# A change to a kernel

A Trainium2 kernel in raw Bass. Each change is traced through the code before it is run; then its result is given, and at the end why.

## The inputs

From the reference program:

~~~python
D_MODEL = 1024
BATCH = 1
SEQ = 512
DEPTH = 2
GRID_W = 64
D_MIX = D_MODEL
ATTN_WIDTH = D_MIX // 2
SSD_WIDTH = D_MIX - ATTN_WIDTH
HEAD_DIM = 64
N_Q_HEADS = ATTN_WIDTH // HEAD_DIM
N_KV_HEADS = 2
KV_WIDTH = N_KV_HEADS * HEAD_DIM
Q_BLOCK = 128
ROPE_THETA = 10000.0
ROPE_AXIS_DIM = HEAD_DIM // 2
SSD_HEAD_DIM = 64
SSD_HEADS = SSD_WIDTH // SSD_HEAD_DIM
SSD_GROUPS = 2
D_STATE = 128
D_CONV = 5
CONV_PAD = D_CONV // 2
CHUNK = 128
CONV_CH = SSD_WIDTH + 2 * SSD_GROUPS * D_STATE
DT_MIN = 0.001
DT_MAX = 0.1
D_IN_PROJ = ATTN_WIDTH + 2 * KV_WIDTH + SSD_WIDTH + CONV_CH + 2 * SSD_HEADS
D_FF = -(-8 * D_MODEL // (3 * 256)) * 256
EPS = 1e-6
CTX_LEN = 256
RMS_EPS = 1e-6
N_MOD = 6
SHORT_W = 3
HY_WIDTH = 512
HY_EMB = 33
HY_FF = 64
HY_FAST = 0.3
HY_SLOW = 1.5
HY_TARGET = 1e-2
HY_SHIFT = 0.05
ML_HEADS = 4
ML_HEAD_DIM = 128
ML_WIDTH = ML_HEADS * ML_HEAD_DIM
ML_CHUNK = 64
IN0_COLS = 3 * HY_WIDTH + 4 * ML_WIDTH + 4 * ML_HEADS
MLA_HEADS = 8
MLA_NOPE = 128
def setup_inputs(seed=0):
    out = dict(first_inputs(seed))
    for name, value in second_inputs(seed + 1).items():
        if name != "x":
            out[name + "_2"] = value
    return out
def setup_inputs(seed=0):
    import zlib
    import numpy as np
    out = dict(_drawn_inputs(seed))
    spreads = {}
    factors = {'q_norm_w': 8.0,
     'k_norm_w': 8.0,
     'conv_b': 3.528,
     'ssd_norm_w': 3.073,
     'norm_ffn_w': 3.036,
     'final_norm_w': 2.734,
     'ctx_2': 2.999,
     'ada_b_0_2': 2.719,
     'norm_mix_0_2': 8.0,
     'norm_ffn_0_2': 31.701,
     'hy_conv_b_2': 8.0,
     'hy_fb1_2': 8.0,
     'hy_fb2_2': 8.0,
     'hy_freq_2': 8.0,
     'ml_norm_g_2': 200.0,
     'ffn_conv_b_0_2': 49.492,
     'ada_b_1_2': 3.098,
     'norm_mix_1_2': 38.583,
     'norm_ffn_1_2': 48.178,
     'mla_q_norm_2': 47.778,
     'mla_kv_norm_2': 59.402,
     'ffn_conv_b_1_2': 64.0,
     'final_norm_2': 24.664,
     'ml_conv_w_2': 8.0,
     'ml_gate_b_2': 3.432}
    for name, (base, spread) in spreads.items():
        noise = np.random.default_rng([zlib.crc32(name.encode()), seed]).standard_normal(out[name].shape)
        drawn = base * np.exp(spread * noise) if base else spread * noise
        out[name] = jnp.asarray(drawn.astype(out[name].dtype))
    for name, factor in factors.items():
        out[name] = (out[name] * factor).astype(out[name].dtype)
    return out
~~~

## The kernel

This version passes the check below. Parts that the changes do not touch are left out, as marked.

~~~python
from contextlib import ExitStack, contextmanager
from itertools import count
import numpy as np
import concourse.bass as bass
from concourse import mybir
F32 = mybir.dt.float32
F32R = mybir.dt.float32r
ALU = mybir.AluOpType
ACT = mybir.ActivationFunctionType
AX = mybir.AxisListType
P = 128
D = 1024
KT = D // P
# ... lines 14 to 16 left out
LT = SEQ // P
FF = 2816
FT = FF // P
# ... lines 20 to 24 left out
SEGS = [(0, CTX), (CTX, SEQ)]
# ... lines 26 to 32 left out
    first = FIRST_SEMAPHORE
# ... lines 34 to 38 left out
class Chain:
    def __init__(self, eng, sem):
        self.eng, self.sem, self.n = eng, sem, 0
    def step(self, ins):
        self.n += 1
        ins.then_inc(self.sem, 1)
        self.eng.wait_ge(self.sem, self.n)
class Ring:
    def __init__(self, nc, ctx, tiles):
# ... lines 48 to 51 left out
        self.arrived = [ctx.enter_context(nc.semaphore("weights_arrived_even", num=100)),
                        ctx.enter_context(nc.semaphore("weights_arrived_odd", num=101))]
# ... lines 54 to 63 left out
    def high(self, act, n):
        if n < len(self.tiles):
            w = self.cols(n)
            act.wait_ge(self.arrived[n % 2], 16 * (n // 2 + 1))
            if n >= 2:
                act.wait_ge(self.product, n - 1)
            act.activation(self.hi[:, n % 2, 0:w], self.raw[:, n % 2, 0:w], ACT.Copy).then_inc(self.high_ready, 1)
# ... lines 71 to 76 left out
    def products(self, pe, n, outs, pairs, before=None):
# ... lines 78 to 89 left out
class Modulation:
    def __init__(self, nc, ctx, weights, out, place):
# ... lines 92 to 95 left out
        self.arrived = [ctx.enter_context(nc.semaphore("ada_even", num=105)),
                        ctx.enter_context(nc.semaphore("ada_odd", num=106))]
        self.used = ctx.enter_context(nc.semaphore("ada_used", num=107))
        self.ready = ctx.enter_context(nc.semaphore("conditions_ready", num=108))
        self.loads = self.computed = 0
        self.first = {}
# ... lines 102 to 108 left out
    def compute(self, dve):
# ... lines 110 to 113 left out
        if a < self.tiles:
# ... lines 115 to 119 left out
            dve.tensor_tensor_reduce(out=self.tile[:, a % 2], in0=self.tile[:, a % 2], in1=self.cond[:, 1], scale=1.0,
                                     scalar=0.0, op0=ALU.mult, op1=ALU.add,
                                     accum_out=self.out[:, a, 1:2]).then_inc(self.used, 1)
class ShiftRows:
# ... lines 124 to 140 left out
    def compute(self, dve):
        a, self.computed = self.computed, self.computed + 1
        if 0 <= a < self.n:
# ... lines 144 to 146 left out
            dve.tensor_tensor_reduce(out=self.prod[:], in0=self.tile[:, a % 2], in1=self.row[:], scale=1.0, scalar=0.0,
                                     op0=ALU.mult, op1=ALU.add, accum_out=self.cols[:, a:a + 1]).then_inc(used, 1)
# ... lines 149 to 186 left out
    def __init__(self, nc, K, R, place, M=None, mix=()):
        self.nc, self.K, self.R, self.place, self.M = nc, K, R, place, M
        self.mix = dict.fromkeys(mix)
        self.counts = dict.fromkeys(SIGNALS, 0)
        self.first = R.at
# ... lines 192 to 209 left out
    def slot(self, t, a, w):
        return self.banks[:, 2 * (t % 3):2 * (t % 3) + 2].rearrange("p b c -> p (b c)")[:, a:a + w]
# ... lines 212 to 252 left out
class Norm:
    def __init__(self, Z, segs, after):
        self.Z, self.segs, self.after = Z, segs, after
# ... lines 256 to 260 left out
        self.before = 0
    def use(self, tiles):
        self.before = tiles
    def sums(self, pe):
        Z, S = self.Z, self.Z.K["squares"][:, self.span]
# ... lines 266 to 277 left out
    def invert(self, dve):
# ... lines 279 to 281 left out
        dve.reciprocal(cols, cols).then_inc(Z.rstd_ready, 1)
# ... lines 283 to 319 left out
class Enter(Stage):
# ... lines 321 to 326 left out
    def scalar(self, act):
        Z, H, S = self.Z, self.H, self.Z.K["squares"]
# ... lines 329 to 339 left out
    def vector(self, dve):
        Z, H, S = self.Z, self.H, self.Z.K["squares"][:, self.span]
# ... lines 342 to 354 left out
class Residual(Stage):
# ... lines 356 to 359 left out
        self.scaled, self.H, self.squares, self.after, self.kept, self.ada = scaled, H, squares, after, kept, ada
        self.twice = twice
        self.first, self.t0 = Z.take_tiles(tiles)
# ... lines 363 to 379 left out
    def square(self, act, j):
        out = self.sq[:, j % 2] if j else self.total
        if self.twice:
            act.activation(out[:, 0:TOK], self.x[:, j], ACT.Square)
            return act.activation(out[:, TOK:TOK + SEQ], self.x[:, j, LAT], ACT.Square,
                                  scale=self.twice.weight[:, j:j + 1])
# ... lines 386 to 421 left out
    def vector(self, dve):
        Z, H = self.Z, self.H
        def follow(j):
# ... lines 425 to 430 left out
            if self.squares and j:
                S = self.total
# ... lines 433 to 466 left out
class Up(Stage):
    def __init__(self, Z, f0, H, hid, norm=None, h_base=None, conv=None, ada=False, rows=None):
        self.rows = rows
        self.Z, self.f0, self.H, self.hid, self.norm, self.h_base, self.conv, self.ada = Z, f0, H, hid, norm, h_base, conv, ada
        self.first, self.t0 = Z.take_tiles(2 * HALF)
# ... lines 472 to 539 left out
    def vector(self, dve):
        Z, K = self.Z, self.Z.K
        pieces = self.H.pieces
        def low(i):
            dve.wait_ge(Z.hidden_hi, self.hi0 + i + 1)
            dve.tensor_tensor(self.hid[1][:, i, 0:self.total], self.ht[:, i % 2, 0:self.total],
                              self.hid[0][:, i, 0:self.total].bitcast(F32), ALU.subtract).then_inc(Z.hidden_split, 1)
# ... lines 547 to 571 left out
        def convolved(i):
# ... lines 573 to 578 left out
            scale = lambda p: K["rstd"][:, self.H.tokens[p][0]:self.H.tokens[p][0] + self.H.tokens[p][1]]
# ... lines 580 to 645 left out
        self.first, self.t0 = Z.take_tiles(len(kinds))
# ... lines 647 to 719 left out
        Z, K, H = self.Z, self.Z.K, self.H
# ... lines 721 to 777 left out
class Twice:
# ... lines 779 to 785 left out
        self.after = after
# ... lines 787 to 789 left out
        self.before = tiles
# ... lines 791 to 808 left out
        act.activation(self.cols(6, 10), self.cols(6, 10), ACT.Sqrt, scale=1.0 / D,
                       bias=Z.K["eps"]).then_inc(Z.root_ready, 1)
    def invert(self, dve):
        Z = self.Z
        dve.wait_ge(Z.root_ready, self.root0 + 1)
        dve.reciprocal(self.cols(0, 6), self.cols(0, 6)).then_inc(Z.rstd_ready, 1)
# ... lines 815 to 819 left out
        dve.reciprocal(self.cols(6, 10), self.cols(6, 10)).then_inc(Z.fine_mean, 1)
# ... lines 821 to 885 left out
class Plain(Stage):
    def __init__(self, Z, tiles, rhs, form, high, low, rest=None, paired=None, also=None, after=None, home=None):
        self.also, self.after, self.home = also, after, home
        self.Z, self.n, self.rhs, self.form = Z, tiles, rhs, form
        self.pair, self.rest, self.paired = (high, low), rest, tiles if paired is None else paired
        self.first, self.t0 = Z.take_tiles(tiles)
# ... lines 892 to 903 left out
    def scalar(self, act):
# ... lines 905 to 907 left out
        for j in range(self.n):
# ... lines 909 to 912 left out
            if self.also and j == 8:
                act.wait_ge(Z.mix["values_in"], 16)
                act.activation(self.also.high[:], self.also.w[:], ACT.Copy).then_inc(Z.mix["values_hi"], 1)
# ... lines 916 to 932 left out
class Latents:
# ... lines 934 to 940 left out
        self.rows = Z.K["squares"]
# ... lines 942 to 955 left out
        Z, on = self.Z, self.Z.mix
# ... lines 957 to 973 left out
    def scalar(self, act, j):
        Z, on = self.Z, self.Z.mix
        if j < self.KV + self.Q:
            act.wait_ge(Z.drained, self.out0 + j + 1)
            if j >= self.KV:
                n = j - self.KV
                act.activation(self.q[0][:, n], self.tokens(j), ACT.Copy,
                               scale=self.q_gain[:, n:n + 1]).then_inc(on["q_hi"], 1)
# ... lines 982 to 999 left out
    def vector(self, dve, j):
        Z, on = self.Z, self.Z.mix
# ... lines 1002 to 1006 left out
        if j == 2:
            dve.wait_ge(on["latent_root"], 1)
            dve.reciprocal(self.kv_cols, self.kv_cols).then_inc(on["latent_inverted"], 1)
# ... lines 1010 to 1019 left out
        if j == 5:
            dve.wait_ge(on["latent_root"], 2)
            dve.reciprocal(self.q_cols, self.q_cols).then_inc(on["latent_inverted"], 1)
# ... lines 1023 to 1026 left out
        self.Z, self.w, self.high, self.low, self.source, self.after = Z, w, high, low, source, after
# ... lines 1028 to 1030 left out
class Values(Stage):
# ... lines 1032 to 1044 left out
        Z, on, H = self.Z, self.Z.mix, self.latents.kv
# ... lines 1046 to 1067 left out
    def scalar(self, act):
        on, W = self.Z.mix, self.weights
        def high(n):
            act.wait_ge(on["rope_turned"], n + 1)
            if n == 0:
                last = act.activation(self.keys_hi, self.keys, ACT.Copy)
            else:
                for m, r in enumerate(self.ROWS):
                    last = act.activation(self.stacked[r, 2 * n - 2 + m], self.queries[r, n - 1], ACT.Copy)
            last.then_inc(on["rope_hi"], 1)
# ... lines 1078 to 1084 left out
    def vector(self, dve):
        Z, on = self.Z, self.Z.mix
        chain = Chain(dve, on["rope_step"])
        def low(n):
            dve.wait_ge(on["rope_hi"], n + 1)
            if n == 0:
                dve.tensor_tensor(self.keys_lo, self.keys, self.keys_hi.bitcast(F32),
                                  ALU.subtract).then_inc(on["rope_lo"], 1)
                return
            for m, r in enumerate(self.ROWS):
                last = dve.tensor_tensor(self.stacked[self.ROWS[1 - m], 2 * n - 2 + m], self.queries[r, n - 1],
                                         self.stacked[r, 2 * n - 2 + m].bitcast(F32), ALU.subtract)
            last.then_inc(on["rope_lo"], 1)
# ... lines 1098 to 1107 left out
def attention(nc, K, heads, keys, scale, score_parts, values, vrows, out, probs_at, turned_at):
# ... lines 1109 to 1111 left out
    with ExitStack() as ctx:
        pr = nc.alloc_sbuf_tensor_at(unique("probs"), [P, 2, keys], F32, offset=probs_at)
        sm = nc.alloc_sbuf_tensor_at(unique("rows"), [P, 2, 4], F32, offset=probs_at + 2 * keys * ROW)
        pt = nc.alloc_sbuf_tensor_at(unique("probs_t"), [P, 2, kt, SEQ], F32, offset=turned_at)
        ps = ctx.enter_context(nc.psum_tensor(unique("scores"), [P, 2, nb, 512], F32))
        pT = ctx.enter_context(nc.psum_tensor(unique("turned"), [P, nb, 4, P], F32))
        po = ctx.enter_context(nc.psum_tensor(unique("mixed"), [P, 2, 512], F32))
        NQ = 4 * heads
        with stage(nc, "scores_ready", "max_ready", "exp_done", "probs_ready", "turned", "turned_copied",
# ... lines 1121 to 1190 left out
            def _(act):
                def copy(n):
# ... lines 1193 to 1197 left out
                    for b in range(nb):
                        c0, c1 = 4 * b, min(4 * b + 4, kt)
                        last = act.activation(pt[:, h % 2, c0:c1, q0:q0 + P], pT[:, b, 0:c1 - c0], ACT.Copy)
                    last.then_inc(turned_copied, 1)
                def high(h):
                    row = 64 * (h % 2) if vrows == 64 else 0
                    act.wait_ge(mixed_ready, h + 1)
                    act.activation(out(h)[0], po[row:row + vrows, h % 2], ACT.Copy).then_inc(mixed_hi, 1)
                for n in range(NQ):
# ... lines 1207 to 1211 left out
                    act.activation(dst, src, ACT.Exp, bias=sm[:, n % 2, 1:2], scale=scale[:, n % 4:n % 4 + 1],
                                   accum_out=sm[:, n % 2, 2:3]).then_inc(exp_done, 1)
                    if n:
                        copy(n - 1)
                    if n % 4 == 1 and n > 4:
                        high(n // 4 - 1)
                copy(NQ - 1)
                high(heads - 1)
# ... lines 1220 to 1225 left out
        at, n, s = min(due, key=lambda d: d[:2])
        due[due.index((at, n, s))] = (next(s, None), n, s)
IN_TILES = ["k", "q0", "q1", "q2", "q3", "v", "dt", "x0", "x1", "x2", "x3", "b0", "b1", "c0", "c1", "z0", "z1", "z2", "z3"]
# ... lines 1229 to 1241 stand in the diff
              "diag_exp": 8, "weights": 8, "scaled_c": 8, "y": 8, "skipped": 8, "gated": 4, "mix_squares": 4,
              "mix_sums": 1, "roots": 1, "inverses": 1, "spreads": 2, "finished": 4, "fine_hi": 4, "fine_lo": 4}
    def __init__(self, Z, c, layer, H, norm, h_base):
        self.Z, self.c, self.layer, self.H, self.norm, self.h_base = Z, c, layer, H, norm, h_base
        self.first, self.t0 = Z.take_tiles(len(IN_TILES))
        self.pace, self.lag, self.free = 1.2, 1.0, 22
        self.on = Z.mix
        norm.use(self.t0)
        at = [0]
        def buf(name, shape, dtype=F32, offset=None):
            size = int(np.prod(shape[1:])) * ROW
            if offset is None:
                offset = at[0]
                at[0] += -(-size // LINE) * LINE
            b = Z.buffer(name, shape, offset, dtype)
            b_at[name] = offset
            return b
# ... lines 1259 to 1262 left out
        self.att_lo = buf("attention_lo", [P, 4, SEQ], F32R)
        self.att_hi = buf("attention_hi", [P, 4, SEQ], F32R, b_at["qkv"] + SEQ * ROW)
# ... lines 1265 to 1269 left out
        self.S = buf("states", [P, 2, 3, SEQ])
        self.bt = buf("b_tokens", [P, 2, LT, P])
        self.sc = buf("bc_scores", [P, 2, LT, P])
# ... lines 1273 to 1280 stand in the diff
        self.sq4 = buf("first_squares", [P, 2, SEQ], F32, b_at["turned_tile"])
        self.rc = buf("head_scales", [P, 40])
        self.sm = buf("softmax_cols", [P, 4, 4])
# ... lines 1284 to 1303 left out
    def wait(self, eng, name, n):
        eng.wait_ge(self.on[name], self.COUNTS[name] * self.layer + n)
# ... lines 1306 to 1309 left out
    def bank(self, n):
        return self.Z.banks[:, n]
# ... lines 1312 to 1315 left out
    def ready(self, pe, k):
        if k < 4:
            self.wait(pe, "out_lo", 4 * k + 4)
# ... lines 1319 to 1338 left out
        Z, on, R = self.Z, self.on, self.Z.R
# ... lines 1340 to 1364 left out
        Z, on, R, c = self.Z, self.on, self.Z.R, self.c
# ... lines 1366 to 1392 left out
        Z, on, R, K = self.Z, self.on, self.Z.R, self.Z.K
# ... lines 1394 to 1433 left out
    def rope_scalar(self, act):
        Z, on, K = self.Z, self.on, self.Z.K
        pn = self.bank(7)
        for i in range(5):
# ... lines 1438 to 1442 left out
            if i == 0:
                yield -3.6
                self.wait(act, "head_sums", 1)
                act.activation(self.rc[:, 0:8], pn[:, 0:8], ACT.Sqrt, scale=1.0 / 64,
                               bias=K["eps"]).then_inc(on["k_root"], 1)
        yield 0.1
        self.wait(act, "head_sums", 5)
# ... lines 1450 to 1456 stand in the diff
            yield (-2.3, -1.95, -1.1, -0.1, 0.9)[i]
            self.wait(act, "roped", i + 1)
            t2 = self.t2[:, i % 2]
            if i:
                last = act.activation(self.att_hi[:, i - 1], t2, ACT.Copy)
            else:
                for m, r in enumerate(self.HEADS):
                    last = act.activation(self.keys_hi[r, m], t2[r], ACT.Copy)
            last.then_inc(self.on["pair_hi"], 1)
    def rope_tensor(self, pe):
        Z, on, K = self.Z, self.on, self.Z.K
        heads = K["ones64"].rearrange("p (h c) -> p h c", h=2)[:, :, 0]
        def swap(i):
            if i == 0:
                self.wait(pe, "k_normed", 1)
            else:
                pe.wait_ge(Z.evacuated, self.t0 + i + 1)
# ... lines 1474 to 1480 stand in the diff
            yield i - 5 + 1.2 + (0.2 if i == 0 else 0)
            self.wait(pe, "k_squared", i + 1)
            if i == 1:
# ... lines 1484 to 1488 left out
            if i == 0:
                yield -3.3
                self.wait(pe, "k_inverted", 1)
                for t in range(LT):
                    for m in range(2):
                        mm = pe.matmul(self.bank(BANK_TURNED)[64 * m:64 * m + 64, t * P:(t + 1) * P],
                                       self.rc[:, 2 * t + m:2 * t + m + 1].broadcast_to([P, 64]), K["ident"],
# ... lines 1496 to 1501 left out
        for t in range(LT):
            mm = pe.transpose(self.bank(BANK_OUT)[:, t * P:(t + 1) * P], self.qkv[:, 5, t * P:(t + 1) * P], K["ident"])
        mm.then_inc(on["v_turned"], 1)
    def rope_vector(self, dve):
        Z, on, K, c = self.Z, self.on, self.Z.K, self.c
        gain = [c("k_norm_w", self.layer), c("q_norm_w", self.layer)]
        step = self.chain(dve, "rope_step")
        def low(i):
            self.wait(dve, "pair_hi", i + 1)
            t2 = self.t2[:, i % 2]
            if i:
                last = dve.tensor_tensor(self.att_lo[:, i - 1], t2, self.att_hi[:, i - 1].bitcast(F32), ALU.subtract)
            else:
                zero = self.HEADS[1]
                dve.tensor_scalar(self.keys_lo[0][zero], K["rope_cos"][zero], 0.0, None, ALU.mult)
                for m, r in enumerate(self.HEADS):
                    last = dve.tensor_tensor(self.keys_lo[m][r], t2[r], self.keys_hi[r, m].bitcast(F32), ALU.subtract)
            last.then_inc(on["pair_lo"], 1)
        yield -5.4
# ... lines 1521 to 1526 stand in the diff
                                     ident[:, 64 + 32 * d:72 + 32 * d], ALU.add)
        step.step(last)
        for x in (self.keys_hi[:, 0], self.keys_hi[:, 1], self.keys_lo[1][:]):
            last = dve.tensor_scalar(x, K["rope_cos"], 0.0, None, ALU.mult)
        step.step(last)
        for i in range(5):
            x = self.qkv[:, i]
            if i == 0:
                yield -3.5
                self.wait(dve, "k_root", 1)
                dve.reciprocal(self.rc[:, 0:8], self.rc[:, 0:8]).then_inc(on["k_inverted"], 1)
                yield -3.1
                self.wait(dve, "k_spread", 1)
                dve.tensor_tensor(x, x, self.bank(BANK_TURNED), ALU.mult).then_inc(on["k_normed"], 1)
# ... lines 1541 to 1546 left out
            self.wait(dve, "swapped", i + 1)
            if i >= 2:
                self.wait(dve, "pair_lo", i - 1)
            if i:
                self.wait(dve, "k_squared", i + 1)
            step.step(dve.scalar_tensor_tensor(x, x, g, K["rope_cos"], ALU.mult, ALU.mult))
            step.step(dve.tensor_tensor(self.t2[:, i % 2], self.bank(BANK_SCORES + i % 2), K["rope_sin"], ALU.mult))
            t2 = self.t2[:, i % 2]
            dve.tensor_tensor(t2, x, t2, ALU.add).then_inc(on["roped"], 1)
            if i:
                low(i - 1)
        low(4)
        yield 0.6
        self.wait(dve, "q_root", 1)
        dve.reciprocal(self.rc[:, 8:40], self.rc[:, 8:40]).then_inc(on["q_inverted"], 1)
    def slot(self, n):
        n -= self.free
        if n < -2:
            return self.pace * (n + self.free) + self.lag + 0.5
        if n < 0:
            return self.head(0) + (-0.05, 0.1)[n + 2]
        if n < 8:
            return self.head(n) + 0.5
        return self.head(8) + 0.5 + self.pace * (n - 8)
    def beside(self, n):
        return self.free <= n < self.free + 8
    def follows(self, n, early, late):
        if self.beside(n):
            return self.head(n - self.free + 1) + late
# ... lines 1576 to 1581 stand in the diff
    def attention_tensor(self, pe):
        on, K = self.on, self.Z.K
        def scores(n):
            m, q = n // 8, slice((n // 2) % 4 * P, (n // 2) % 4 * P + P)
            if n >= 2:
                self.wait(pe, "exp", n - 1)
            else:
                self.wait(pe, "pair_lo", 5)
            out, hi, lo = self.bank(BANK_SCORES + n % 2), self.keys_hi[:, n % 2], self.keys_lo[n % 2][:]
            pe.matmul(out, self.att_hi[:, m, q], hi, start=True, stop=False)
            pe.matmul(out, self.att_hi[:, m, q], lo, start=False, stop=False)
            pe.matmul(out, self.att_lo[:, m, q], hi, start=False, stop=True).then_inc(on["scores"], 1)
        def turn(n):
            self.wait(pe, "exp", n + 1)
# ... lines 1596 to 1599 left out
            for t in range(LT):
                mm = pe.transpose(self.bank(BANK_TURNED)[:, t * P:(t + 1) * P], self.probs[:, n % 2, t * P:(t + 1) * P],
                                  K["ident"])
# ... lines 1603 to 1622 stand in the diff
        scores(1)
        for n in range(STEPS):
            yield self.slot(n)
            if n + 2 < STEPS:
                scores(n + 2)
# ... lines 1628 to 1640 stand in the diff
            self.wait(act, "max", n + 1)
# ... lines 1642 to 1648 stand in the diff
                self.wait(act, "mixed", n - 1)
            act.activation(self.pt[:, n % 2], self.bank(BANK_TURNED).rearrange("p (t c) -> p t c", t=LT),
# ... lines 1651 to 1659 stand in the diff
            exp(n)
        for n in range(STEPS):
            if self.beside(n):
                yield self.slot(n) + 0.4
                copy(n)
            yield self.follows(n, 0.3, 0.4)
            if n + 2 < STEPS:
                exp(n + 2)
# ... lines 1668 to 1679 stand in the diff
            s = self.sm[:, n % 4]
# ... lines 1681 to 1706 stand in the diff
            top(n)
        for n in range(STEPS):
# ... lines 1709 to 1725 stand in the diff
    def ssd_tensor(self, pe):
        Z, on, K = self.Z, self.on, self.Z.K
        yield 2.4
        pe.wait_ge(Z.evacuated, self.t0 + 7)
        self.wait(pe, "q_root", 1)
        o = self.bank(BANK_AUX)
        for t in range(LT):
            mm = pe.transpose(o[:, 16 * t:16 * t + 16], self.sq[0:16, t * P:(t + 1) * P], K["ident"][0:16, 0:16])
# ... lines 1734 to 1745 left out
        o = self.bank(BANK_AUX)
# ... lines 1747 to 1751 left out
        for t in range(LT):
# ... lines 1753 to 1756 left out
            for m in range(4):
                mm = pe.transpose(self.bank(BANK_AUX)[:, m * P:(m + 1) * P], self.conv[:, m, t * P:(t + 1) * P], K["ident"])
# ... lines 1759 to 1826 left out
        on, K = self.on, self.Z.K
# ... lines 1828 to 1848 left out
    def ssd_scalar(self, act):
        Z, on, K = self.Z, self.on, self.Z.K
# ... lines 1851 to 1853 left out
        act.activation(self.dta[:], self.dta[:], ACT.Exp, scale=-1.0).then_inc(on["dt_log"], 1)
# ... lines 1855 to 1863 left out
        act.activation(self.rows[0:64], self.bank(BANK_AUX)[0:64], ACT.Copy).then_inc(on["rows_hi"], 1)
# ... lines 1865 to 1874 left out
        for i in range(2):
            yield 22.25 + 0.5 * i
            self.wait(act, "aux_ready", 11 + i)
            act.activation(self.S[:, i, 2 * i], self.bank(BANK_AUX), ACT.Copy).then_inc(on["aux_free"], 1)
# ... lines 1879 to 1895 left out
        on, K = self.on, self.Z.K
# ... lines 1897 to 1911 left out
    def ssd_vector(self, dve):
        Z, on, K, c = self.Z, self.on, self.Z.K, self.c
        step = self.chain(dve, "dt_step")
# ... lines 1915 to 1944 left out
        for i in range(2, 6):
# ... lines 1946 to 1950 left out
            dve.tensor_tensor(at, at, self.bank(BANK_AUX), ALU.add).then_inc(on["aux_free"], 1)
# ... lines 1952 to 1978 left out
    def norm_vector(self, dve):
        on, c = self.on, self.c
# ... lines 1981 to 1987 left out
        dve.reciprocal(self.ncols[:], self.ncols[:]).then_inc(on["inverses"], 1)
# ... lines 1989 to 2001 left out
    def ssd_pool(self, pool):
        on, K = self.on, self.Z.K
        masks = K["masks"].unsqueeze(2).broadcast_to([P, 2, LT, P])
        def weighted(i):
            d, t = STATES[i]
            by = self.wdec[:, 0, t, 8 * d:8 * d + 8].unsqueeze(2).broadcast_to([P, 8, 64])
            if i == 0:
                self.wait(pool, "aux_free", 1)
                self.wait(pool, "roped", 5)
# ... lines 2011 to 2053 left out
class Gates:
# ... lines 2055 to 2068 left out
        Z, on = self.Z, self.Z.mix
# ... lines 2070 to 2076 left out
    def scalar(self, act, j):
        Z, on = self.Z, self.Z.mix
        if j == self.AT + 1:
            act.wait_ge(on["gates_abs"], 1)
            act.activation(self.u, self.u, ACT.Exp, scale=-1.0).then_inc(on["gates_exp"], 1)
            act.wait_ge(on["gates_exp"], 1)
            act.activation(self.u, self.u, ACT.Ln, bias=1.0).then_inc(on["gates_log"], 1)
        if j == self.AT + 8:
            act.wait_ge(on["gate_cols"], 1)
            act.activation(self.emcol, Z.spread_ps[:, 1, 0:384].rearrange("p (t r) -> p t r", t=6), ACT.Exp,
                           scale=-1.0).then_inc(on["gate_cols_copied"], 1)
    def scans(self, dve, out, d0, d1, op0, op1):
        for rows, a, e, start in ((slice(0, 32), 0, TOK, 0.0), (slice(32, 64), CTX - 1, None, 0.0),
                                  (slice(32, 64), TOK - 1, CTX - 1, out[32:64, 0:1])):
# ... lines 2091 to 2093 left out
        Z, on = self.Z, self.Z.mix
# ... lines 2095 to 2114 left out
class Cells(Stage):
# ... lines 2116 to 2120 left out
    RUNS = [(h, d) for h in range(4) for d in range(2)]
    STEPS = [(h, d, j) for h, d in RUNS for j in ((0, 1, 5, 4, 3, 2), (1, 0, 5, 4, 3, 2))[d]]
# ... lines 2123 to 2129 left out
        def buf(name, shape, dtype=F32):
            b = Z.buffer(name, shape, at[0], dtype)
            at[0] += -(-int(np.prod(shape[1:])) * ROW // LINE) * LINE
            return b
        self.S = buf("scores", [P, 6, TOK])
        self.Pw = buf("weights_st", [P, 2, TOK])
        self.Dc = buf("decays", [P, 2, TOK])
        self.vt = buf("v_tokens", [P, 6, 4, P + 1])
# ... lines 2138 to 2146 left out
    def bank(self, t):
        n = 2 * (t % 3)
        return self.Z.banks[:, n:n + 2]
# ... lines 2150 to 2178 left out
        Z, on, K, qk = self.Z, self.Z.mix, self.Z.K, self.qk
# ... lines 2180 to 2256 left out
    def scalar(self, act):
        Z, on, K = self.Z, self.Z.mix, self.Z.K
        Mb, S, Dc = self.Mb, self.S, self.Dc
# ... lines 2260 to 2267 left out
        def copy_scores(h, tile):
            for n in range(self.PER_HEAD * h, self.PER_HEAD * (h + 1)):
# ... lines 2270 to 2276 left out
                act.activation(S[:, j, a:a + w], self.bank(self.last - 2)[:, n % 2, 0:w], ACT.Copy,
                               scale=P ** -0.5).then_inc(on["cell_scores_copied"], 1)
# ... lines 2279 to 2317 left out
        act.activation(self.sq[:, 3], self.sq[:, 3], ACT.Sqrt, scale=1.0 / P, bias=K["eps"]).then_inc(on["cell_root"], 1)
    def ended(self, h):
        return 1 + 9 * (h + 1)
    def vector(self, dve):
        Z, on, K = self.Z, self.Z.mix, self.Z.K
        Mb, S, Dc, Pw, dn, vt, hy = self.Mb, self.S, self.Dc, self.Pw, self.dn, self.vt, self.hy
# ... lines 2324 to 2383 left out
        def inverse(n, heads):
            dve.wait_ge(on["cell_root"], n)
            dve.reciprocal(self.sq[:, heads], self.sq[:, heads]).then_inc(on["cell_inverse"], 1)
# ... lines 2387 to 2415 left out
def hyena(nc, K, c, hy, dram, mixed, high, low, base, end, early):
    HALVES_OF = [(0, CTX), (CTX, SEQ)]
    ORDER = [(1, 0), (1, 1), (0, 0)]
    with ExitStack() as ctx:
# ... lines 2420 to 2436 left out
        I = [sb("ctx_idft", [P, 2, 1, 2, P])]
# ... lines 2438 to 2447 left out
        u, r, first = (over(name, [64, TOK], ab_at + n * TOK * ROW)
                       for n, name in enumerate(("angle", "turns", "first_hidden")))
# ... lines 2450 to 2453 left out
        pt = ctx.enter_context(nc.psum_tensor(unique("hyena_ps"), [P, 4, 2, 512], F32))
        with stage(nc, "mlp_in", "decay_in", "inverse_in", "mlp_ready", "mlp_read", "angle_ready",
# ... lines 2456 to 2469 left out
            def _(pe):
# ... lines 2471 to 2475 left out
                def half(slot, p, seg, k, data, ready):
                    S = 1 + seg
# ... lines 2478 to 2534 left out
                def back(out, seg, m, k, data):
                    a, L2 = HALVES_OF[seg][0], HALVES_OF[seg][1] // 2
                    for p in range(2):
                        if k == 0:
                            pe.matmul(out[:, p * L2:(p + 1) * L2], turns_by[:, m],
                                      hy[:, 8 + m, a + p:a + p + 2 * L2 - 1:2], start=p == 0 or not seg, stop=False)
                        for q in range(2):
                            mm = pe.matmul(out[:, p * L2:(p + 1) * L2], data[:, p, q, m * P:(m + 1) * P],
                                           I[seg][:, q, k, p], start=False, stop=k == seg and q == 1 and (p == 1 or not seg))
                    return mm
# ... lines 2545 to 2558 left out
                for m in range(4):
                    back(long(m), 1, m, 1, cg[1]).then_inc(y_ready, 1)
# ... lines 2561 to 2567 left out
            def _(act):
# ... lines 2569 to 2571 left out
                def odds(n, slot):
# ... lines 2573 to 2575 left out
                    act.activation(odd[n % 2], pt[:, slot], ACT.Copy).then_inc(odd_copied, 1)
                sine(0, first[:])
                for m in range(4):
                    act.activation(turns_by[:, m], K["ident"], ACT.Copy,
                                   scale=c("hy_bias")[:, m:m + 1]).then_inc(bias_turned, 1)
# ... lines 2581 to 2585 left out
                act.activation(last_row[:, 1, 0:1], hid[:, CTX:CTX + 1], ACT.Copy,
                               scale=-1.0).then_inc(columns_ready, 1)
# ... lines 2588 to 2590 left out
                for m in range(4, 8):
                    act.activation(high[:, m - 4], mixed[:, m], ACT.Copy).then_inc(left_hi, 1)
# ... lines 2593 to 2595 left out
                for n, (seg, m) in enumerate(LEAVES):
                    act.wait_ge(left, n + 1)
                    act.activation(by_parity(high[:, 4 + m], seg), parts(made[n % 2], seg), ACT.Copy).then_inc(left_hi, 1)
            @block.vector
            def _(dve):
# ... lines 2601 to 2619 left out
                def combine(n, slot, out):
# ... lines 2621 to 2623 left out
                    dve.tensor_tensor(out[:, 1], pt[:, slot], odd[n % 2], ALU.subtract).then_inc(even_read, 1)
# ... lines 2625 to 2644 left out
                def rest(n):
                    seg, m = LEAVES[n]
                    dve.wait_ge(left_hi, 4 + n + 1)
                    dve.tensor_tensor(by_parity(low[0][:, m], seg), parts(made[n % 2], seg),
                                      by_parity(high[:, 4 + m], seg).bitcast(F32), ALU.subtract).then_inc(left_lo, 1)
# ... lines 2650 to 2684 left out
        self.nc, self.K = nc, K
# ... lines 2686 to 2688 left out
        first = 4 * TOK * ROW
# ... lines 2690 to 2692 left out
        self.vt = at("v_tokens", [P, 6, D], first)
# ... lines 2694 to 2718 left out
        own, both = form_of(SEGS[1:]), form_of(SEGS)
# ... lines 2720 to 2737 left out
ROW = 4
# ... lines 2739 to 2766 left out
    def line(self, nc, K, R, high, M=None, mix=()):
# ... lines 2768 to 2789 left out
BOTH = dict(tokens=SEGS, columns=WIDE, padded=PSEG, v=[1, 0], extra=2)
# ... lines 2791 to 2809 left out
        Z, K, ins, X = self.Z, self.Z.K, self.ins, self.X
# ... lines 2811 to 2840 left out
        Z.M.first[first] = self.n
# ... lines 2842 to 2866 left out
def build(nc, ins, places, out, stop=None):
    K = {"stop": stop}
    with ExitStack() as ctx:
        def sb(name, shape):
            return ctx.enter_context(nc.sbuf_tensor(name, shape, F32))
        K["x_at"] = (nc.sbuf_base + PHASE - 1) // PHASE * PHASE
        X = ctx.enter_context(nc.sbuf_tensor("x", [P, KT, TOK], F32, align_bytes=PHASE))
# ... lines 2874 to 2892 left out
        kept = nc.dram_tensor("x_kept", (P, KT, TOK), F32).ap()
# ... lines 2894 to 2900 left out
        high = 2 * KT * SEQ * ROW
# ... lines 2902 to 2912 left out
        for layer in range(2):
# ... lines 2914 to 2916 left out
            mixed = Residual(Z, KT, mix.operand, X, latent, H=H, squares=True, after=mix.ready)
# ... lines 2918 to 2960 left out
        def mixed_pairs(k):
            low = mixed_lo[:, k] if k < 4 else cells_lo[:, k - 4]
# ... lines 2963 to 2967 left out
        mixed = Residual(Z, KT, mixed_pairs, X, SEGS, vec(0, 2, BOTH["v"]), H=H, squares=True, kept=kept,
# ... lines 2969 to 2982 left out
        mixed = Residual(Z, KT, form_of(latent).operand(Hm), X, latent, vec(1, 2, [0]), H=H, squares=True, kept=kept,
# ... lines 2984 to 3006 left out
def constants():
# ... lines 3008 to 3020 left out
    inv = 10000.0 ** (-np.arange(0, 32, 2) / 32.0)
# ... lines 3022 to 3028 left out
    for seg, (_, L) in enumerate(SEGS):
# ... lines 3030 to 3036 left out
        S = L // (2 * P)
# ... lines 3038 to 3047 left out
def lay_out(i):
    a = constants()
    vec = {}
    on = on_partitions
# ... lines 3052 to 3054 left out
    for n in range(2):
# ... lines 3056 to 3074 left out
        if n == 1:
            rows = up.T.reshape(2, FT, P, D)
# ... lines 3077 to 3122 left out
def kernel(**inputs):
# ... lines 3124 to 3127 left out
    ins = {name: nc.dram_tensor(f"in_{name}", a.shape, F32, kind="ExternalInput").ap()
# ... lines 3129 to 3135 left out
~~~

## The check

Each version is built for the chip and then run in the instruction-level simulator with its race detector on. The run must end, and the outputs must be finite and agree with the reference within bounds. A version can fail by a data race, a semaphore race, a deadlock, NaN or inf, wrong values, a read of memory that it has not written, or a refusal by the build. The simulator fills memory that was never written with NaN and refuses most reads of bytes that still belong to an earlier tile.

## Change 1, to the kernel above

~~~diff
--- before.py
+++ after.py
@@ -1229,13 +1229,13 @@
 FIRST_CONV, FIRST_Z = IN_TILES.index("x0"), IN_TILES.index("z0")
 STEPS = 32
 STATES = [(0, 0), (1, 3), (0, 1), (1, 2), (0, 2), (1, 1)]
-BANK_SCORES, BANK_TURNED, BANK_OUT, BANK_BACK, BANK_AUX = 2, 4, 5, 6, 7
+BANK_SCORES, BANK_TURNED, BANK_OUT, BANK_AUX = 2, 4, 5, 7
 class FirstMix(Stage):
     HEADS = [slice(0, 64), slice(64, P)]
     COUNTS = {"k_squared": 5, "head_sums": 5, "k_root": 1, "k_inverted": 1, "k_spread": 1, "k_normed": 1, "q_root": 1,
-              "q_inverted": 1, "swapped": 5, "roped": 5, "rope_step": 15, "pair_hi": 5, "pair_lo": 5, "v_turned": 1, "v_copied": 1,
+              "q_inverted": 1, "swapped": 5, "roped": 5, "rope_step": 16, "pair_hi": 5, "pair_lo": 5, "v_turned": 1, "v_copied": 1,
               "scores": STEPS, "max": STEPS, "max_step": STEPS, "exp": STEPS, "turned": STEPS, "turned_copied": STEPS,
-              "mixed": STEPS, "sum_inverted": STEPS, "token_rows": STEPS, "out_turned": 16, "out_hi": 16, "out_lo": 16,
+              "mixed": STEPS, "sum_inverted": 16, "token_rows": 16, "out_hi": 16, "out_lo": 16,
               "pads": 1, "first_tap": 8, "tap": 24, "conv_done": 8, "conv_silu": 2, "z_silu": 1, "dt_abs": 1, "dt_turned": 1,
               "dt_log": 3, "dt_step": 3, "dt_ready": 1, "rows_hi": 1, "rows_lo": 1, "aux_ready": 16, "aux_free": 16,
               "state_weights": 6, "state_scaled": 4, "decays": 8, "decayed": 8, "masked": 8, "diag": 8,
@@ -1273,8 +1273,9 @@
         self.rows = buf("sum_rows", [P, SEQ], F32R)
         self.probs = buf("probs", [P, 2, SEQ])
         self.pt = buf("probs_t", [P, 2, LT, P])
-        self.vt = buf("v_tokens", [P, LT, P])
-        self.ot = buf("out_tokens", [P, 4, P])
+        self.vt = buf("v_tokens", [P, LT, 3 * 64])
+        self.ot = buf("out_rows", [P, 2, P])
+        self.inv = buf("inverse_sums", [P, 2, P])
         self.t2 = buf("turned_tile", [P, 2, SEQ])
         self.sq = buf("head_squares", [P, SEQ])
         self.xw = buf("x_weighted", [P, 3, SEQ], F32, b_at["turned_tile"])
@@ -1450,7 +1451,8 @@
         act.activation(self.rc[:, 8:40], pn[:, 8:40], ACT.Sqrt, scale=1.0, bias=K["eps64"]).then_inc(on["q_root"], 1)
         yield 0.6
         self.wait(act, "v_turned", 1)
-        act.activation(self.vt[:], self.bank(BANK_OUT).rearrange("p (t c) -> p t c", t=LT),
+        act.activation(self.vt[:].rearrange("p t (n c) -> p t n c", n=3)[:, :, 0:3:2],
+                       self.bank(BANK_OUT).rearrange("p (t n c) -> p t n c", t=LT, n=2),
                        ACT.Copy).then_inc(on["v_copied"], 1)
     def pairs_scalar(self, act):
         for i in range(5):
@@ -1474,7 +1476,7 @@
             if i >= 2:
                 self.wait(pe, "roped", i - 1)
             if i == 0:
-                self.wait(pe, "rope_step", 4)
+                self.wait(pe, "rope_step", 5)
             pe.matmul(self.bank(BANK_SCORES + i % 2), self.swaps[:, min(i, 1)], self.qkv[:, i], start=True,
                       stop=True).then_inc(on["swapped"], 1)
         for i in range(5):
@@ -1521,6 +1523,7 @@
         for n in range(2):
             step.step(dve.tensor_scalar(self.swaps[:, n], K["swap"], gain[n], None, ALU.mult))
         step.step(dve.memset(K["eps64"], 64 * EPS))
+        step.step(dve.memset(self.vt[:, :, 64:P], 1.0))
         ident = K["ident"]
         for d in range(2):
             last = dve.tensor_tensor(self.sel[:, 8 * d:8 * d + 8], ident[:, 32 * d:32 * d + 8],
@@ -1576,6 +1579,8 @@
         if self.free - 2 <= n < self.free:
             return self.head(0) + late - (0.28, 0)[n - self.free + 2]
         return self.slot(n) + early
+    def out(self, p):
+        return self.bank(BANK_OUT).rearrange("p (n m c) -> p n m c", n=2, m=2)[:, p % 2]
     def scale(self, n):
         col = 8 + 8 * (n // 8) + 2 * ((n // 2) % 4) + n % 2
         return self.rc[:, col:col + 1]
@@ -1603,20 +1608,15 @@
             mm.then_inc(on["turned"], 1)
         def mix(n):
             self.wait(pe, "turned_copied", n + 1)
-            if n:
-                self.wait(pe, "token_rows", n)
-            else:
+            p, m = n // 2, n % 2
+            if n == 0:
                 self.wait(pe, "v_copied", 1)
-            r, o = 64 * (n % 2), self.bank(BANK_OUT)[:, 0:64]
+            if m == 0 and p >= 2:
+                self.wait(pe, "token_rows", p - 1)
+            o = self.out(p)[:, m]
             for t in range(LT):
-                mm = pe.matmul(o, self.pt[:, n % 2, t], self.vt[:, t, r:r + 64], start=t == 0, stop=t == LT - 1)
+                mm = pe.matmul(o, self.vt[:, t, 64 * m:64 * m + P], self.pt[:, m, t], start=t == 0, stop=t == LT - 1)
             mm.then_inc(on["mixed"], 1)
-        def back(p):
-            self.wait(pe, "token_rows", 2 * p + 2)
-            if p:
-                self.wait(pe, "out_lo", p)
-            pe.transpose(self.bank(BANK_BACK)[:, 0:P], self.ot[:, p % 4],
-                         K["ident"]).then_inc(on["out_turned"], 1)
         yield 1.1
         scores(0)
         yield 1.2
@@ -1628,13 +1628,8 @@
             turn(n)
             if n:
                 mix(n - 1)
-            if n % 2 and n >= 5:
-                back((n - 5) // 2)
         yield self.slot(STEPS)
         mix(STEPS - 1)
-        for p in range((STEPS - 1 - 5) // 2 + 1, STEPS // 2):
-            yield self.slot(STEPS) + 0.5 + 0.3 * (p - STEPS // 2 + 2)
-            back(p)
     def attention_scalar(self, act):
         on = self.on
         def exp(n):
@@ -1642,7 +1637,7 @@
             if n >= 2:
                 self.wait(act, "turned", n - 1)
             act.activation(self.probs[:, n % 2], self.bank(BANK_SCORES + n % 2), ACT.Exp, bias=self.sm[:, n % 4, 1:2],
-                           scale=self.scale(n), accum_out=self.sm[:, n % 4, 2:3]).then_inc(on["exp"], 1)
+                           scale=self.scale(n)).then_inc(on["exp"], 1)
         def copy(n):
             self.wait(act, "turned", n + 1)
             if n >= 2:
@@ -1651,9 +1646,8 @@
                            ACT.Copy).then_inc(on["turned_copied"], 1)
         def high(p):
             m, qt = p // 4, p % 4
-            self.wait(act, "out_turned", p + 1)
-            act.activation(self.att_hi[:, m, qt * P:(qt + 1) * P],
-                           self.bank(BANK_BACK)[:, 0:P],
+            self.wait(act, "token_rows", p + 1)
+            act.activation(self.att_hi[:, m, qt * P:(qt + 1) * P], self.ot[:, p % 2],
                            ACT.Copy).then_inc(on["out_hi"], 1)
         for n in range(2):
             yield 1.3 + 0.1 * n
@@ -1668,12 +1662,11 @@
             if not self.beside(n):
                 yield self.slot(n) + (0.2 if n == self.free - 2 else 0.4)
                 copy(n)
-            if n % 2 and n >= 5:
+            if n % 2 and n >= 3:
                 yield self.follows(n, 0.6, 0.42)
-                high((n - 5) // 2)
-        for p in range((STEPS - 1 - 5) // 2 + 1, STEPS // 2):
-            yield self.slot(STEPS) + 0.65 + 0.3 * (p - STEPS // 2 + 2)
-            high(p)
+                high((n - 3) // 2)
+        yield self.slot(STEPS) + 0.65
+        high(STEPS // 2 - 1)
     def attention_vector(self, dve):
         on = self.on
         def top(n):
@@ -1681,26 +1674,24 @@
             self.wait(dve, "scores", n + 1)
             if n == 0:
                 self.wait(dve, "q_inverted", 1)
-            if n >= 4:
-                self.wait(dve, "token_rows", n - 3)
             dve.tensor_reduce(s[:, 0:1], self.bank(BANK_SCORES + n % 2), AX.X, ALU.max).then_inc(on["max_step"], 1)
             self.wait(dve, "max_step", n + 1)
             dve.tensor_scalar(s[:, 1:2], s[:, 0:1], self.scale(n), -1.0, ALU.mult, ALU.mult).then_inc(on["max"], 1)
-        def rows(n):
-            s, p = self.sm[:, n % 4], n // 2
-            self.wait(dve, "mixed", n + 1)
-            dve.reciprocal(s[:, 3:4], s[:, 2:3]).then_inc(on["sum_inverted"], 1)
-            self.wait(dve, "sum_inverted", n + 1)
-            if p >= 4:
-                self.wait(dve, "out_turned", p - 3)
-            dve.tensor_scalar(self.ot[:, p % 4, 64 * (n % 2):64 * (n % 2) + 64],
-                              self.bank(BANK_OUT)[:, 0:64], s[:, 3:4], None,
-                              ALU.mult).then_inc(on["token_rows"], 1)
+        def rows(p):
+            o, inv, out = self.out(p), self.inv[:, p % 2], self.ot[:, p % 2]
+            first, second = self.HEADS
+            self.wait(dve, "mixed", 2 * p + 2)
+            dve.reciprocal(inv[first], o[second, 0])
+            dve.reciprocal(inv[second], o[first, 1]).then_inc(on["sum_inverted"], 1)
+            self.wait(dve, "sum_inverted", p + 1)
+            if p >= 2:
+                self.wait(dve, "out_hi", p - 1)
+            dve.tensor_tensor(out[first], o[first, 0], inv[first], ALU.mult)
+            dve.tensor_tensor(out[second], o[second, 1], inv[second], ALU.mult).then_inc(on["token_rows"], 1)
         def low(p):
             m, qt = p // 4, p % 4
             self.wait(dve, "out_hi", p + 1)
-            dve.tensor_tensor(self.att_lo[:, m, qt * P:(qt + 1) * P],
-                              self.bank(BANK_BACK)[:, 0:P],
+            dve.tensor_tensor(self.att_lo[:, m, qt * P:(qt + 1) * P], self.ot[:, p % 2],
                               self.att_hi[:, m, qt * P:(qt + 1) * P].bitcast(F32), ALU.subtract).then_inc(on["out_lo"], 1)
         for n in range(2):
             yield 1.3 + 0.1 * n
@@ -1709,17 +1700,16 @@
             yield self.follows(n, 0.2, 0.3)
             if n + 2 < STEPS:
                 top(n + 2)
-            if n:
+            if n and n % 2 == 0:
                 yield self.follows(n, 0.35, 0.35)
-                rows(n - 1)
-            if n % 2 and n >= 5:
+                rows(n // 2 - 1)
+            if n % 2 and n >= 3:
                 yield self.follows(n, 0.7, 0.55)
-                low((n - 5) // 2)
+                low((n - 3) // 2)
         yield self.slot(STEPS) + 0.3
-        rows(STEPS - 1)
-        for p in range((STEPS - 1 - 5) // 2 + 1, STEPS // 2):
-            yield self.slot(STEPS) + 0.75 + 0.3 * (p - STEPS // 2 + 2)
-            low(p)
+        rows(STEPS // 2 - 1)
+        yield self.slot(STEPS) + 0.75
+        low(STEPS // 2 - 1)
     def aux_room(self, pe, u):
         if u:
             self.wait(pe, "aux_free", u)
~~~

### Trace

1. The hunks, in order.
- Constants: `BANK_BACK` (bank 6) goes; `rope_step` 15→16; `sum_inverted` and `token_rows` 32→16; `out_turned` goes.
- Buffers: `vt` becomes [P,4,192], `ot` [P,2,128], and `inv` [P,2,128] is new.
- `v_copied` copy: writes columns 0:64 and 128:192 of each `vt` tile.
- `swap(0)` waits `rope_step` 5; DVE adds a memset of `vt[:, :, 64:P]`.
- `out(p)`: the half `p % 2` of bank 5.
- PE: `mix` makes `vt` stationary and writes [128,128]; `back` goes.
- ACT: `exp` loses `accum_out`; `high` reads `ot`, two steps earlier.
- DVE: `top` loses its `token_rows` wait; `rows` runs per pair; `low` reads `ot`.

2. Shapes of the new product. For m=0 the stationary is `vt[:, t, 0:128]`, V0 then ones; for m=1 it is 64:192, ones then V1. With `pt[:, m, t]` moving, the output is [128 channels, 128 queries]. Partitions 0–63 hold head 0 and 64–127 its sum for m=0; m=1 is reversed. `rows` takes `o[second, 0]` and `o[first, 1]` as sums, and `o[first, 0]` and `o[second, 1]` as values. The halves match, and four t-tiles sum over all 512 keys. `ot` is already channel by token, so dropping the transpose keeps the `att_hi` layout.

3. Who writes `vt` before `mix(0)`? ACT writes both V parts, with [P,4,2,64] on each side. DVE writes 64:128 at step 4: swaps are 1 and 2, `eps64` is 3, memset 4, `sel` 5. PE waits for `rope_step` 5 in `swap(0)`, ahead of attention, and for `v_copied` 1 in `mix`. All 192 columns are covered. The count is 3+1+1+1+2·5 = 16, as declared. Lines that could alias `vt` are partly left out and are not judged.

4. Space: `vt` grows by 1024 B per partition, `ot` shrinks by 1024 and `inv` adds 1024, a net 1 KiB. The total cannot be formed. `xw` spans `turned_tile` and the following `sq`, whose adjacency is unchanged.

5. Does `top(n)` now overwrite `sm[:, n%4]` too early? It waits for `scores` n+1, and `scores(n)` waits for `exp` n-1. For n=4 that means `exp` 0..2 are done, so `exp(0)`, the reader of slot 0, is finished. The removed wait protected columns 2 and 3, which nothing printed in attention uses now.

6. Operands of `rows`. `reciprocal(inv[first], o[second, 0])` reads PSUM partitions 64–127 and writes SBUF 0–63; `rope_vector.low` uses different starts in the same way. Each multiply has one PSUM and one SBUF input, both starting on the same partition. The first reciprocal has no increment, but the second's `sum_inverted` is waited for; the Trainium skill calls the VectorE queue strict FIFO, and the second instruction is behind the first.

7. `ot` and `inv` reuse. At p=2, `rows` waits `out_hi` 1, so `high(0)` has read `ot` slot 0; `low(0)` was issued in DVE trip 3, and `rows(2)` in trip 6 waits `sum_inverted` 3, from a reciprocal behind `low(0)` on DVE, before it writes `ot`. `inv` slot 0 was last read by the multiplies of `rows(0)`; `mix(4)` waits `token_rows` 1, and `rows(2)` waits `mixed` 6, so that read is over.

8. Could the new order deadlock? For p=0: PE trip 2 issues `mix(1)`, fed by `copy(1)`. DVE trip 2 runs `rows(0)` on `mixed` 2. ACT trip 3 runs `high(0)` after `copy(3)`, which needs `turned` 4 and `mixed` 2. DVE trip 3 runs `top(5)`, then `low(0)`. Each need is issued earlier. At the end, `rows(14)` is in trip 30, and `rows(15)`, `high(15)` and `low(15)` follow the loops. Counts reach 16. No cycle appears in the printed lines.

9. Bank 5. `p (n m c)` with n=2, m=2, c=128 places both pair halves in one 2 KiB bank: pair 0 at bytes 0–1023 and pair 1 at 1024–2047. Both use all four quadrants. May PE write one half while DVE reads the other? The old `mix(n)` waited for `token_rows` n on every trip, so the bank had one user at a time. The new guard is `if m == 0 and p >= 2: self.wait(pe, "token_rows", p - 1)`.

10. First trips: `mix(0)` and `mix(1)` fill half 0, then DVE starts `rows(0)` on `mixed` 2. `mix(2)` has p=1, so it has no `token_rows` wait; it needs only `turned_copied` 3. Does that imply `rows(0)`? `copy(2)` waits `turned` 3 and `mixed` 1; on ACT it follows `exp(4)`, which needs `max` 5 from `top(4)`. `top(4)` stands in DVE trip 2 just before `rows(0)`, not after it. `high(0)`, the first ACT wait for `token_rows`, comes in trip 3, after both `copy(2)` and `copy(3)`. Thus neither `mix(2)` nor `mix(3)` is ordered behind `rows(0)`.

11. A middle trip, p=6: `mix(12)` waits `token_rows` 5, meaning `rows(4)` done; `rows(5)` reads half 1 meanwhile. `copy(12)` in ACT trip 12 follows `high(4)` of trip 11, which again proves only `rows(4)`. The last pair: `mix(30)` waits 14, that is `rows(13)`, with `rows(14)` unordered. The addresses differ, so no byte overlaps, but bank and quadrants coincide.

12. Is that a fault with distinct bytes? The Trainium skill's PSUM page says a TensorE write and a VectorE access in one bank × quadrant at the same time raise `PSUM_COLLISION`, disjoint columns included, and asks for a guard by bank and quadrant, not address. Does timing keep them apart? `rows` is four DVE instructions, three waits among them, while ACT does one `exp` and one `copy`; nothing fixes the result. Elsewhere the printed double buffers take whole banks: `BANK_SCORES + n % 2`, `po[..., h % 2]`.

13. `start=True` for pair p+1 clears the bank's written bits, but pair p's groups have already ended and its data stays. This gives no wrong sum.

14. Weighing: arithmetic, initialisation, counts and waits of the new scheme close in steps 2–8. What stays open is bank 5 split between PE writes and DVE reads with no order between them, on nearly every pair. Forecast: a PSUM bank conflict between `mix(2p+2)` or `mix(2p+3)` and `rows(p)`, with doubt only about whether the check meets the overlap.

Verdict before the run: it fails with a data race (chance of passing: 34 in 100).

### Result

The version failed with a data race.

~~~text
PsumBankConflict: PSUM bank conflict (core 0): PE WRITE(banks_136) and the earlier DVE READ(banks_136) both use PSUM bank 5, partitions 0-31, and nothing orders them: the earlier instruction is DVE instruction #89 and engine PE is only synchronized with DVE instructions through #86.
Prior Instruction I-11695 : DVE TensorTensor wait:S[sum_inverted]>=1 out=[dt.float32@out_rows_20_72_set:[[256, 64], [1, 128]]] in=[dt.float32@banks_136_set+2560:[[4096, 64], [1, 128]], dt.float32@inverse_sums_21_73_set:[[256, 64], [1, 128]]] op=AluOpType.mult 
Current Instruction I-1200 :  PE Matmult wait:S[turned_copied]>=3 out=[dt.float32@banks_136_set+2816:[[4096, 128], [1, 128]]] in=[dt.float32@probs_t_18_70_set:[[1024, 128], [1, 128]], dt.float32@v_tokens_19_71_set:[[768, 128], [1, 128]]] start_tensor_calc=True stop_tensor_calc=False tile_size=(128, 128) tile_position=(0, 0) 
~~~

## Trying a fix

Step 10 found it: I-1200 (`turned_copied` 3, +2816) is `mix(2)` in half 1; I-11695 (DVE #89, +2560) is the first multiply of `rows(0)`, and PE knows DVE through #86 only. `mix(2p)` must wait for `rows(p-1)`; bank 6's left-out users are unknown.

~~~diff
--- before.py
+++ after.py
@@ -1612,6 +1612,6 @@
             if n == 0:
                 self.wait(pe, "v_copied", 1)
-            if m == 0 and p >= 2:
-                self.wait(pe, "token_rows", p - 1)
+            if m == 0 and p:
+                self.wait(pe, "token_rows", p)
             o = self.out(p)[:, m]
             for t in range(LT):
~~~

`token_rows` p covers every bank 5 read of `rows(p-1)`, and `mix(2p+1)` follows `mix(2p)` on PE. No deadlock is expected: `rows(p-1)` stands in DVE trip 2p and `mix(2p)` in PE trip 2p+1, the places where the original already had this handover. Counts and space do not change. The remaining risk is a fault the first one hid, such as the `vt` memset meeting an aliased buffer in layer 1, or wrong values. Chance of passing: 87 in 100.

The patched version passed the check.

The pass confirms that waiting for `rows(p-1)` before `mix(2p)` removes the conflict and, in the simulator, that the new wait causes no deadlock; the patched version was not run on a chip. It cures the fault. It gives up the overlap of `mix(2p)` with `rows(p-1)` that the two halves were to allow, though one wait still serves each pair. The product with ones stays, and the hidden fault that the forecast feared did not show.

## Why change 1 failed

The Trainium skill's PSUM page gives the deciding rule: order two engines by bank × 32-partition quadrant, even where their bytes are disjoint. Before the change, `if n: self.wait(pe, "token_rows", n)` kept one user in the bank.

A chip could be harmed too: the skill page measures `PSUM_COLLISION` when such accesses overlap in time, and colliding reads mostly get some wrong data; whether these do on a chip was not run.

The trace in hindsight. The trace's forecast was right. Steps 9 and 10 decided it: the shared bank, and `mix(2)` held back by `turned_copied` 3 alone.

Step 6, "`rope_vector.low` uses different starts in the same way", is false: there output and inputs all use the same `r`. The printed precedent is the `low` that waits `rope_hi`, with `self.stacked[self.ROWS[1 - m], ...]`.

Step 9, "on every trip", is false: under `if n:` the call `mix(0)` waited `v_copied` instead.

Step 10, "neither `mix(2)` nor `mix(3)` is ordered behind `rows(0)`", is false for `mix(3)`: `copy(3)` follows `exp(5)`, which waits `max` 6 from `top(5)`, and `top(5)` stands in DVE trip 3, behind `rows(0)`. For p = 0 the open write in step 14's forecast is therefore `mix(2)` alone.

Step 12, "three waits among them", is false for `rows(0)` and `rows(1)`: `if p >= 2` drops `out_hi`, leaving two.

The result settles step 14's doubt whether the check meets the overlap. The patched version's pass supports steps 2 to 5, 7 and 8 in the simulator, and step 6 apart from its precedent. No second fault was named.

To carry over. When a change double-buffers a PSUM accumulator by halves, check whether both halves lie in one bank × quadrant; a guard two pairs back leaves the write of one half unordered against the other engine's read of the other half, unless another wait orders them.
